# A change to a kernel

A Trainium2 kernel in raw Bass. Each change is traced through the code before it is run; then its result is given, and at the end why.

## The inputs

From the reference program:

~~~python
D_MODEL = 1024
BATCH = 1
SEQ = 1024
DEPTH = 1
GRID_W = 64
CTX_LEN = 256
RET_HEADS = 4
RET_DV = D_MODEL // (2 * RET_HEADS)
RET_DK = RET_DV // 2
HG_HEADS = 4
HG_DV = D_MODEL // (2 * HG_HEADS)
HG_DK = HG_DV
RET_QK_W = RET_HEADS * RET_DK
RET_V_W = RET_HEADS * RET_DV
HG_K_W = HG_HEADS * HG_DK
HG_V_W = HG_HEADS * HG_DV
PROJ_WIDTHS = (RET_QK_W, RET_QK_W, RET_V_W, RET_V_W, HG_K_W, HG_K_W, HG_K_W, HG_V_W, HG_V_W)
PROJ_W = sum(PROJ_WIDTHS)
CHUNK = 64
ROPE_BASE = 10000.0
EPS = 1e-6
N_EXPERTS = 32
TOP_K = 4
D_FF = D_MODEL
SWIGLU_LIMIT = 7.0
SWIGLU_ALPHA = 1.702
MOE_BLOCK = 128
kernel_name = "hybrid_retention_hgrn2_moe_dit"
_drawn_inputs = setup_inputs
def setup_inputs(seed: int = 0) -> dict:
    key = jax.random.key(seed)
    ks = jax.random.split(key, 20)
    f32 = jnp.float32
    sd = D_MODEL ** -0.5
    nrm = lambda k, s: jax.random.normal(k, s, f32)
    return {
        "x": nrm(ks[0], (BATCH, SEQ, D_MODEL)),
        "c": nrm(ks[1], (BATCH, D_MODEL)),
        "ctx": nrm(ks[2], (BATCH, CTX_LEN, D_MODEL)),
        "c_ctx": nrm(ks[3], (D_MODEL,)),
        "w_ada": nrm(ks[4], (DEPTH, D_MODEL, 6 * D_MODEL)) * sd,
        "b_ada": nrm(ks[5], (DEPTH, 6 * D_MODEL)) * 0.02,
        "norm_mix_w": 1.0 + 0.02 * nrm(ks[6], (DEPTH, D_MODEL)),
        "norm_ffn_w": 1.0 + 0.02 * nrm(ks[7], (DEPTH, D_MODEL)),
        "w_in": nrm(ks[8], (DEPTH, D_MODEL, PROJ_W)) * sd,
        "w_out": nrm(ks[9], (DEPTH, D_MODEL, D_MODEL)) * sd,
        "hg_lb": nrm(ks[10], (DEPTH + 1, 2, HG_K_W)) * 0.5,
        "hg_norm_w": 1.0 + 0.02 * nrm(ks[11], (DEPTH, HG_DV)),
        "router_w": nrm(ks[12], (DEPTH, D_MODEL, N_EXPERTS)) * sd,
        "router_b": nrm(ks[13], (DEPTH, N_EXPERTS)) * 0.01,
        "w1": nrm(ks[14], (DEPTH, N_EXPERTS, D_MODEL, 2 * D_FF)) * sd,
        "b1": nrm(ks[15], (DEPTH, N_EXPERTS, 2 * D_FF)) * 0.02,
        "w2": nrm(ks[16], (DEPTH, N_EXPERTS, D_FF, D_MODEL)) * (D_FF ** -0.5),
        "b2": nrm(ks[17], (DEPTH, N_EXPERTS, D_MODEL)) * 0.02,
        "norm_final_w": 1.0 + 0.02 * nrm(ks[18], (D_MODEL,)),
    }
def setup_inputs(seed=0):
    import zlib
    import numpy as np
    out = dict(_drawn_inputs(seed))
    spreads = {}
    factors = {'hg_lb': 2.714,
     'hg_norm_w': 2.982,
     'router_b': 2.855,
     'b1': 6.587,
     'b2': 8.0,
     'norm_final_w': 2.874}
    for name, (base, spread) in spreads.items():
        noise = np.random.default_rng([zlib.crc32(name.encode()), seed]).standard_normal(out[name].shape)
        drawn = base * np.exp(spread * noise) if base else spread * noise
        out[name] = jnp.asarray(drawn.astype(out[name].dtype))
    for name, factor in factors.items():
        out[name] = (out[name] * factor).astype(out[name].dtype)
    return out
~~~

## The kernel

This version passes the check below. Parts that the changes do not touch are left out, as marked.

~~~python
from contextlib import ExitStack
from itertools import accumulate
import numpy as np
import concourse.bass as bass
from concourse import mybir
F32 = mybir.dt.float32
F32R = mybir.dt.float32r
U32 = mybir.dt.uint32
I32 = mybir.dt.int32
ALU = mybir.AluOpType
ACT = mybir.ActivationFunctionType
AX = mybir.AxisListType
P = 128
D = 1024
KT = D // P
CTX, SEQ = 256, 1024
CT, LT = CTX // P, SEQ // P
NT = CT + LT
N = CTX + SEQ
HEADS = 4
# ... lines 21 to 23 left out
NE = 32
TOPK = 4
EPS = 1e-6
CAP = 256
# ... lines 28 to 38 left out
def constants():
# ... lines 40 to 66 left out
    offsets = np.stack([SEQ + q.reshape(-1, P).T, np.zeros((P, CAP // P))], 2).reshape(P, -1)
    out["first_list"] = np.concatenate([np.tile(q[None], (P, 1)), out["tokens"] - SEQ, offsets], 1).astype(f)
# ... lines 69 to 77 left out
    def __init__(self, engine, sem, base=0):
        self.engine, self.sem, self.base, self.n = engine, sem, base, 0
# ... lines 80 to 88 left out
class Machine:
    def __init__(self, nc, ctx):
        self.nc, self.ctx, self.sem_ctx, self.sems = nc, ctx, ctx, []
    def sb(self, name, shape, dt=F32):
        return self.ctx.enter_context(self.nc.sbuf_tensor(name, shape, dt))
    def sb_twice(self, name, shape):
        at = -(-self.nc.sbuf_base // 32) * 32
        x = self.sb(name, shape)
        return x, self.nc.alloc_sbuf_tensor_at(name + "_r", shape, F32R, offset=at)
    def ps(self, name, shape=(P, 512), dt=F32):
        return self.ctx.enter_context(self.nc.psum_tensor(name, list(shape), dt))
    def sem(self, name):
        self.sems.append(self.sem_ctx.enter_context(self.nc.semaphore(name)))
        return self.sems[-1]
# ... lines 103 to 111 left out
def modulate(nc, m, dram, keep):
    with ExitStack() as ctx:
# ... lines 114 to 155 left out
        ident = keep["ident"]
        block = ctx.enter_context(nc.Block())
        @block.sync
        def _(sp):
# ... lines 160 to 181 left out
        def _(act):
# ... lines 183 to 207 left out
        def _(v):
# ... lines 209 to 253 left out
        def _(pe):
# ... lines 255 to 292 left out
    at = h * P + (O_ZF, O_ZB, O_HQ)[i]
# ... lines 294 to 297 left out
def hgrn2(nc, m, dram, keep):
    with ExitStack() as ctx:
# ... lines 300 to 305 left out
        NF, FB = len(FINE), 2 * FINE[0]
# ... lines 307 to 311 left out
        slots, slots_r, uT, ulo, uhi, ident = keep["slots"], keep["slots_r"], keep["uT"], keep["uT_r"], keep["uhi"], keep["ident"]
        AN = CTX + HN
        at = lambda name, size, offset, dt=F32R: nc.alloc_sbuf_tensor_at(name, [P, size], dt, offset=offset)
# ... lines 315 to 344 left out
        picked = t.sb("h_picked", [P, NF, FB])
# ... lines 346 to 371 left out
        pj = [t.ps(f"h_pj{i}") for i in range(2)]
        ps = [t.ps(f"h_ps{i}") for i in range(4)]
        po = t.ps("h_po")
# ... lines 375 to 380 left out
        S = {x: t.sem("h_" + x) for x in names}
# ... lines 382 to 430 left out
        def _(sp):
# ... lines 432 to 504 left out
        def _(pe):
# ... lines 506 to 560 left out
            def early_rows(x):
                if x < 2:
                    pe.wait_ge(S["q_ready"], 2 * HEADS - 1 + x)
# ... lines 564 to 587 left out
            def updates(h):
                pe.wait_ge(S["picked"], 2 * LT * h)
# ... lines 590 to 599 left out
            def scores(h, j):
                half, i = divmod(j, HT)
                out = ps[j % 4]
                if j >= 4:
                    pe.wait_ge(S["picked"], 2 * (LT * h + j - 3))
# ... lines 605 to 621 left out
            def output(h, j):
# ... lines 623 to 626 left out
                pe.wait_ge(S["picked"], 2 * n + 1)
# ... lines 628 to 631 left out
                pe.matmul(po[:, at], st[j % 2][:], val[:, CT + j, :], start=True, stop=False)
                for d in range(2):
                    pe.matmul(po[:, at], qdec[d][:, j * P:(j + 1) * P], state[d][:, j, :], start=False, stop=False)
                for a in range(0, P, FB):
# ... lines 636 to 641 stand in the diff
            values(1, (2,))
            for x in range(2, FIRST_ROWS):
                values(x, (0, 1, 2))
# ... lines 645 to 662 left out
            for h in range(HEADS):
# ... lines 664 to 683 left out
                    if j >= HT + 2:
                        output(h, j - 2)
                if more:
# ... lines 687 to 702 stand in the diff
                j = 0 if x < 2 else 1 if x < 6 else 2
                tok = slice(x * P, (x + 1) * P)
                act.wait_ge(keep["u_ready"], KT * (j + 1))
                act.activation(uhi[:, :, tok], uT[:, :, tok], ACT.Copy).then_inc(S["u_high"], 1)
            def high_values(half):
                act.wait_ge(keep["hv_w_in"][half], 16)
                act.activation(vhi[half][:], slots[2 + half][:], ACT.Copy).then_inc(S["vw_high"], 1)
            def high_chunk(n):
                act.wait_ge(w_in[n % 2], 16 * (n // 2 + 1))
                act.activation(Whi[n % 2], W[n % 2], ACT.Copy).then_inc(S["cw_high"], 1)
            def high_gates(pair):
                act.wait_ge(gw_in[pair], 16)
                act.activation(g_hi[pair][:], g_raw[pair][:], ACT.Copy).then_inc(S["gw_high"], 1)
            def high_early(half):
                act.wait_ge(keep["p_w_in"][half], 16)
                act.wait_ge(S["u_done"], 6 * HEADS)
                act.activation(early_hi[half][:], slots[half][:], ACT.Copy).then_inc(S["early_high"], 1)
            def value(x):
# ... lines 721 to 723 left out
                act.activation(vout[x % 4][:], ps[x % 4][:], ACT.Copy).then_inc(S["v_copied"], 1)
            def output_gate(x):
# ... lines 726 to 728 left out
                act.activation(gout[x % 2][:], gate_bank(x)[:, 0:PAIR], ACT.Copy).then_inc(S["g_copied"], 1)
            def copy_z(h, i):
# ... lines 731 to 738 left out
                act.activation(to, pj[i % 2][:, 0:z - a], ACT.Copy).then_inc(S["z_copied"], 1)
            def logs(h):
# ... lines 741 to 748 left out
                for d in range(2):
                    act.wait_ge(S["z_sig"], 4 * h + 2 * d + 2)
                    for (x, _), (to, _), (ahead, _) in zip(key_pieces(h, d), cum_pieces(h), ahead_pieces(h)):
                        act.activation(ahead[:, :, 1:STEP] if d else to, tiles(x) if d else x, ACT.Ln, scale=bound[:, h, d, 1:2], bias=bound[:, h, d, 0:1]).then_inc(S["logf"], 1)
# ... lines 753 to 777 left out
            def query_sig(h, j):
# ... lines 779 to 783 left out
                act.activation(q[:, j * 512:(j + 1) * 512], pj[j][:], ACT.Tanh, scale=0.5).then_inc(S["q_sig"], 1)
            def turned_keys(h, n):
# ... lines 786 to 789 left out
                act.activation(ktok[d][:, 4 * g:4 * g + m_, :], tb[n % 2][:, 0:m_ * P].rearrange("p (i n) -> p i n", i=m_), ACT.Copy).then_inc(S["ktok_ready"], 1)
            def gate_sig(h):
# ... lines 792 to 795 left out
                act.activation(gate_tanh(h), gate_row, ACT.Tanh, scale=0.5).then_inc(S["g_tanh"], 1)
                act.wait_ge(S["g_tanh"], h + 1)
                act.activation(gate_tanh(h), gate_tanh(h), ACT.Copy, scale=0.5, bias=0.5).then_inc(S["g_sig"], 1)
            def early_rows(x):
# ... lines 800 to 807 left out
                act.activation(keep["rqk"][:, row_of(x), :], pj[x % 2][:], ACT.Copy).then_inc(S["rows_taken"], 1)
# ... lines 809 to 835 left out
            def roots(h, half):
                act.wait_ge(S["o_done"], LT * h + (half + 1) * HT)
                act.wait_ge(S["o_ready"], LT * h)
                for j in range(half * HT, half * HT + HT):
                    if h or j:
                        act.wait_ge(S["squared"], LT * h + j)
                    act.activation(sq[:], po[:, (j % HT) * P:(j % HT + 1) * P], ACT.Square, accum_out=ms[:, j:j + 1]).then_inc(S["squared"], 1)
# ... lines 843 to 931 left out
        def _(g):
# ... lines 933 to 976 left out
        def _(v):
# ... lines 978 to 1021 left out
                v.scalar_tensor_tensor(q[:, at], q[:, at], 1.0, pj[j][:], ALU.add, ALU.mult).then_inc(S["q_ready"], 1)
# ... lines 1023 to 1052 left out
            def states(h, d):
# ... lines 1054 to 1059 left out
                U = lambda i: ups[3 * d + i // 4][:, (i % 4) * P:(i % 4 + 1) * P]
# ... lines 1061 to 1068 left out
            def pick(h, j):
# ... lines 1070 to 1075 left out
                v.tensor_tensor(st[j % 2][:], ps[j % 4][:, 0:P], far[:], ALU.mult).then_inc(S["picked"], 1)
                v.tensor_tensor(picked[:], ps[j % 4][:, P:P + NF * FB].rearrange("p (r n) -> p r n", r=NF), masks[:], ALU.mult).then_inc(S["picked"], 1)
                v.wait_ge(S["picked"], 2 * n + 2)
                v.tensor_reduce(near[j % 2][:], picked[:].rearrange("p r n -> p n r"), AX.X, ALU.add).then_inc(S["st_ready"], 1)
            def finish(h, half):
                v.wait_ge(S["root_ready"], 2 * h + half + 1)
                v.wait_ge(S["gate_ready"], h + 1)
                for j in range(half * HT, half * HT + HT):
                    v.scalar_tensor_tensor(gate[:, j, :], po[:, (j % HT) * P:(j % HT + 1) * P], ms[:, j:j + 1], gate[:, j, :], ALU.mult, ALU.mult).then_inc(S["o_ready"], 1)
# ... lines 1085 to 1170 left out
def project_retention(nc, m, dram, keep):
    with ExitStack() as ctx:
# ... lines 1173 to 1187 left out
        S = {x: t.sem("p_" + x) for x in names}
# ... lines 1189 to 1192 left out
        acc = keep["rg"][:].rearrange("p i n -> p (i n)")
# ... lines 1194 to 1200 left out
        def _(sp):
# ... lines 1202 to 1227 left out
        def _(g):
            t.clear_stale(g)
        @block.tensor
        def _(pe):
# ... lines 1232 to 1238 stand in the diff
                    if n == 1 and i == 6:
                        pe.wait_ge(S["row_set"], 1)
                        pe.wait_ge(S["ada_added"], CHUNKS)
                        for j in range(KT):
                            mm = pe.matmul(prow[0:KT, :], row_of[:, j, :], acc[:, j * 512:(j + 1) * 512], start=(j == 0), stop=(j == KT - 1))
# ... lines 1244 to 1247 left out
                    for k in range(KT):
                        s = (2 * n + k // KH) % SLOTS
                        if n and i == first and k % KH == 0:
                            if n == 1:
                                keep_warm(6)
# ... lines 1253 to 1259 left out
        def _(act):
            def high(n, half):
                i = (2 * n + half) % SLOTS
                act.wait_ge(w_in[i], 16 * ((2 * n + half) // SLOTS + 1))
                act.activation(whi[i][:], slots[i][:], ACT.Copy).then_inc(S["w_high"], 1)
            for n, (to, first, end) in enumerate(JOBS):
                if n == 2:
                    act.wait_ge(S["row_summed"], 1)
                for i in range(first, end):
# ... lines 1269 to 1274 left out
                    if n < 2:
                        act.activation(to[:, i - first, :], pb[x % 4][:], ACT.Copy).then_inc(S["taken"], 1)
# ... lines 1277 to 1279 left out
        def _(v):
# ... lines 1281 to 1334 left out
def retention(nc, m, dram, keep):
    with ExitStack() as ctx:
# ... lines 1337 to 1350 left out
        pu = [t.ps(f"r_pu{i}") for i in range(3)]
        ps = t.ps("r_ps")
        po = [t.ps(f"r_po{i}") for i in range(2)]
        names = """rows_in power_set dve kd_ready qk_turned qT_ready kT_ready qdT_ready
        u_done states_ready s_done st_ready o_done squared mean_ready root_ready o_ready""".split()
        S = {x: t.sem("r_" + x) for x in names}
        o = keep["ret_o"]
        ident = keep["ident"]
# ... lines 1359 to 1362 left out
        def _(sp):
# ... lines 1364 to 1368 left out
        def _(pe):
            def turn_qk(h):
                for g in range(2):
                    pe.wait_ge(S["qT_ready"], 2 * max(0, h - 1) + (g + 1 if h else 0))
                    pe.wait_ge(S["kT_ready"], 2 * max(0, h - 1) + (g + 1 if h else 0))
                    for i in range(4):
                        tt = pe.transpose(tb[g][:, i * P:(i + 1) * P], rqk[:, CT + 4 * g + i, h * P:(h + 1) * P], ident[:])
                    tt.then_inc(S["qk_turned"], 1)
            def updates(h):
                pe.wait_ge(S["kd_ready"], h + 1)
                if h:
                    pe.wait_ge(S["states_ready"], h)
                for g in range(3):
                    for i in range(4 if g < 2 else 2):
                        mm = pe.matmul(pu[g][:, i * P:(i + 1) * P], kd[h % 2][:, 4 * g + i, :], rv[:, 4 * g + i, h * P:(h + 1) * P], start=True, stop=True)
                    mm.then_inc(S["u_done"], 1)
            def scores(h, g):
# ... lines 1386 to 1389 left out
                for i in range(4):
                    mm = pe.matmul(ps[:, i * P:(i + 1) * P], kT[h % 2][:, 4 * g + i, :], qT[h % 2][:, 4 * g + i, :], start=True, stop=True)
                mm.then_inc(S["s_done"], 1)
            def outputs(h, g):
                pe.wait_ge(S["states_ready"], h + 1)
# ... lines 1395 to 1398 left out
                for i in range(4):
                    j = 4 * g + i
                    pe.matmul(po[g][:, i * P:(i + 1) * P], qdT[h % 2][:, j, :], state[h % 2][:, j, :], start=True, stop=False)
                    mm = pe.matmul(po[g][:, i * P:(i + 1) * P], st[h % 2][:, j, :], rv[:, CT + j, h * P:(h + 1) * P], start=False, stop=True)
                mm.then_inc(S["o_done"], 1)
# ... lines 1404 to 1426 stand in the diff
                g.wait_ge(S["qT_ready"], 2 * h + k + 1)
                if h >= 2:
                    g.wait_ge(S["o_done"], 2 * (h - 2) + k + 1)
                at = slice(4 * k, 4 * k + 4)
                for b in range(2):
                    g.wait_ge(S["qdT_ready"], 4 * h + 2 * k + b)
                    row = rows[:, b, h].unsqueeze(1).to_broadcast((RDK, 4, P))
# ... lines 1434 to 1456 left out
        def _(act):
# ... lines 1458 to 1465 left out
            def turned_qk(h):
                for g in range(2):
# ... lines 1468 to 1471 left out
                    act.activation(qT[h % 2][:, 4 * g:4 * g + 4, :], tb[g][0:RDK, :].rearrange("p (i n) -> p i n", i=4), ACT.Copy).then_inc(S["qT_ready"], 1)
                    act.activation(kT[h % 2][:, 4 * g:4 * g + 4, :], tb[g][RDK:, :].rearrange("p (i n) -> p i n", i=4), ACT.Copy).then_inc(S["kT_ready"], 1)
            def roots(h, g):
# ... lines 1475 to 1477 left out
                for i in range(4):
# ... lines 1479 to 1481 left out
                    act.activation(sq[:], po[g][:, i * P:(i + 1) * P], ACT.Square, accum_out=ms[h % 2][:, j:j + 1]).then_inc(S["squared"], 1)
# ... lines 1483 to 1497 left out
        def _(v):
            c = Steps(v, S["dve"])
            def states(h):
# ... lines 1501 to 1504 left out
                U = lambda b, i: pu[i // 4][b * RDK:(b + 1) * RDK, (i % 4) * P:(i % 4 + 1) * P]
# ... lines 1506 to 1516 left out
                v.sem_inc(S["states_ready"], 1)
            def masked(h, g):
# ... lines 1519 to 1521 left out
                v.tensor_tensor(st[h % 2][:, 4 * g:4 * g + 4, :], ps[:].rearrange("p (i n) -> p i n", i=4), decay[:, h].unsqueeze(1).to_broadcast((P, 4, P)), ALU.mult).then_inc(S["st_ready"], 1)
            def finish(h, g):
                v.wait_ge(S["root_ready"], 2 * h + g + 1)
                for j in range(4 * g, 4 * g + 4):
                    v.scalar_tensor_tensor(o[:, h, j, :], po[g][:, (j % 4) * P:(j % 4 + 1) * P], ms[h % 2][:, j:j + 1], gate[:, j, h * P:(h + 1) * P], ALU.mult, ALU.mult).then_inc(S["o_ready"], 1)
# ... lines 1527 to 1537 left out
def route(nc, m, dram, keep):
    with ExitStack() as ctx:
# ... lines 1540 to 1542 left out
        scale, shift = t.sb("o_scale", [P, D]), t.sb("o_shift", [P, D])
# ... lines 1544 to 1552 left out
        NB = CAP // P
        mhi = [nc.alloc_sbuf_tensor_at(f"o_mhi{j}", [P, KT, P], F32R, offset=keep["xg_at"][j]) for j in range(2)]
# ... lines 1555 to 1568 left out
        top = t.sb("o_top", [P, LT, 8])
        topi = t.sb("o_topi", [P, LT, 8], U32)
# ... lines 1571 to 1585 left out
        desti = t.sb("o_desti", [P, LT * TOPK], U32)
# ... lines 1587 to 1591 left out
        tb = [t.ps(f"o_tb{i}") for i in range(2)]
        py = [t.ps(f"o_py{j}", [P, 2, 512]) for j in range(2)]
        small, pb = t.ps("o_small"), t.ps("o_pb")
        pl, pp = small[:, 0:2 * P], small[:, 2 * P:]
# ... lines 1596 to 1602 stand in the diff
        zeroed bias_in bias_high bias_ready first_high b1_in b1_turned
        b2_in b2_scaled b2_high b2_ready gates_ready gates_turned gates_high gates_low shared_done sum_part sum_ready
        gate_kept first_hot xg_set listed list_made""".split()
        S = {n: t.sem("o_" + n) for n in names}
# ... lines 1607 to 1609 left out
        ident = keep["ident"]
# ... lines 1611 to 1614 left out
        assert nc.sbuf_base <= keep["top"]
# ... lines 1616 to 1618 left out
        def _(sp):
# ... lines 1620 to 1623 left out
            for n, dst in enumerate((g1, shift, scale)):
                sp.dma_start(dst[:], dram["ada_rows"][:, n * D:(n + 1) * D].to_broadcast((P, D))).then_inc(S["const_in"], 16)
            sp.dma_start(fw[:], dram["norm_ffn_w"].to_broadcast((P, D))).then_inc(S["const_in"], 16)
# ... lines 1627 to 1629 left out
            sp.dma_start(rb[:], dram["router_b"].to_broadcast((P, NE))).then_inc(S["const_in"], 16)
# ... lines 1631 to 1633 left out
            sp.dma_start(first[:], dram["first_list"]).then_inc(S["const_in"], 16)
# ... lines 1635 to 1639 left out
            sp.dma_start(g2rows[:], dram["ada_rows"][:, 3 * D:].to_broadcast((P, D))).then_inc(S["b2_in"], 16)
# ... lines 1641 to 1657 left out
            sp.wait_ge(S["y_done"], LT + 1)
# ... lines 1659 to 1669 left out
        def _(pe):
# ... lines 1671 to 1680 left out
            def project_out(i):
# ... lines 1682 to 1698 left out
                mm.then_inc(S["y_done"], 1)
            def project_last(i):
                pe.wait_ge(S["h_ready"], i - 1)
                for n in range(2):
# ... lines 1703 to 1714 left out
                    mm.then_inc(S["y_done"], 1)
# ... lines 1716 to 1741 left out
            def turn_gates(i):
                pe.wait_ge(S["gates_ready"], i + 1)
                pe.wait_ge(S["sum_ready"], min(i, LT - 3))
                pe.transpose(pg(i), gates4[i % 2][:].rearrange("p g e -> p (g e)"), ident[:]).then_inc(S["gates_turned"], 1)
# ... lines 1746 to 1755 left out
            def first_list(tiles):
                pe.wait_ge(S["first_hot"], 2 * tiles[-1] + 2)
                pe.wait_ge(S["gate_kept"], tiles[-1] + 1)
                if tiles[0] == 0:
                    pe.wait_ge(S["vT_ready"], 2 * LT)
                for i in tiles:
                    for b in range(NB):
                        mm = pe.matmul(listed[:, b, :], first_hot[:, i, b * P:(b + 1) * P], first_pair[:, i, :], start=(i == 0 and b == 0), stop=(i == LT - 1), skip_group_check=True)
                if tiles[-1] == LT - 1:
                    mm.then_inc(S["listed"], 1)
# ... lines 1766 to 1772 stand in the diff
                    if i == 0:
                        keep_warm(14, 1)
                    turn_merged(i + 1)
# ... lines 1776 to 1788 left out
            keep_warm(7)
            places(LT - 2)
            last_rows(LT - 3)
# ... lines 1792 to 1803 stand in the diff
            pe.wait_ge(S["unit_step"], 1)
            pe.matmul(pl[0:NE, 0:1], earlier[0:NE, 0:NE], n_parts[:], start=True, stop=True).then_inc(S["counted"], 1)
            last_rows(LT - 1)
# ... lines 1807 to 1809 left out
            pe.wait_ge(S["list_made"], 2)
            for i in range(4):
# ... lines 1812 to 1818 stand in the diff
                for n in range(2):
                    act.wait_ge(S["m_turned"], 2 * i + n + 1)
                    act.activation(mhi[i % 2][:, 4 * n:4 * n + 4, :], tb[n][:].rearrange("p (k n) -> p k n", k=4), ACT.Copy).then_inc(S["mhi_ready"], 1)
            def root(i):
# ... lines 1823 to 1827 left out
                act.activation(ms[i % 2][:], ms[i % 2][:], ACT.Sqrt, scale=1.0 / D, bias=eps[:]).then_inc(S["root_ready"], 1)
# ... lines 1829 to 1831 left out
            def turned_rows(i):
                for n in range(2):
                    act.wait_ge(S["v_turned"], 2 * i + n + 1)
                    act.wait_ge(S["logits_done"], i)
                    act.activation(vT[:, 4 * n:4 * n + 4, :], tb[n][:].rearrange("p (k n) -> p k n", k=4), ACT.Copy).then_inc(S["vT_ready"], 1)
            act.wait_ge(S["set"], 3)
            for j in range(SLOTS):
                act.wait_ge(keep["w_out_in"][j], 16)
                act.activation(whi[j][:], raw[j][:], ACT.Copy).then_inc(S["whi_made"], 1)
                if j == 0:
                    high_rows(0)
            def high_gates(i):
                act.wait_ge(S["gates_turned"], i + 1)
                act.wait_ge(S["shared_done"], 2 * max(0, i - 1))
                act.activation(gT[i % 2][:], pg(i), ACT.Copy).then_inc(S["gates_high"], 1)
            for i in range(LT):
# ... lines 1848 to 1855 left out
                if i == 2:
                    act.wait_ge(S["b2_scaled"], 1)
                    act.activation(b2rows[:], b2raw[:], ACT.Copy).then_inc(S["b2_high"], 1)
                if i == LT - 1:
                    act.activation(warm[:], eps[:], ACT.Sqrt)
                if i == 2:
                    act.wait_ge(S["bias_in"], 16 * 2)
                    act.activation(bias[:], yo[:].rearrange("p b n -> p (b n)"), ACT.Copy).then_inc(S["bias_high"], 1)
                if i:
                    turned_rows(i - 1)
            high_gates(LT - 3)
# ... lines 1867 to 1872 stand in the diff
            act.wait_ge(S["y_done"], LT + 1)
            for i in range(RING - 1):
                act.wait_ge(keep["w_in"][i], 16)
                act.activation(whi[i][:], raw[i][:], ACT.Copy).then_inc(S["first_high"], 1)
            act.wait_ge(S["first_high"], RING - 1)
        @block.vector
        def _(v):
# ... lines 1880 to 1885 left out
            def residual(i):
                h = x[i % XS]
                v.wait_ge(S["y_done"], i + 1)
# ... lines 1889 to 1893 left out
            def residual_last(i):
# ... lines 1895 to 1897 left out
                for n in range(2):
                    at = slice(n * 512, (n + 1) * 512)
                    v.wait_ge(S["y_done"], i + n + 1)
# ... lines 1901 to 1915 left out
            def choose(i):
# ... lines 1917 to 1921 left out
                v.tensor_tensor(ex[:, i, :], top[:, i, 0:TOPK], top[:, i, 0:1].to_broadcast((P, TOPK)), ALU.subtract).then_inc(S["top_ready"], 1)
# ... lines 1923 to 1941 left out
            def gates_by_expert(i):
# ... lines 1943 to 1948 left out
                v.tensor_copy(gates4[i % 2][:], gate_of[:].unsqueeze(1).to_broadcast((P, 4, NE))).then_inc(S["gates_ready"], 1)
# ... lines 1950 to 2024 left out
            c.link(v.tensor_tensor(more[:, 1, :], cnt[:, 0:1].to_broadcast((NE, PARTS)), begin, ALU.subtract))
            c.link(v.tensor_scalar(more[:, 0, :], more[:, 1, :], 0.0, None, ALU.is_gt))
            c.link(v.memset(more[0:1, 0, 0:1], 1.0))
# ... lines 2028 to 2034 stand in the diff
            v.wait_ge(S["unit_step"], 1)
            v.wait_ge(S["counted"], 2)
            c.link(v.tensor_copy(cnt[:, 1:2], pl[0:NE, 0:1]))
            c.link(v.tensor_tensor(more[:, 2, :], cnt[:, 1:2].to_broadcast((NE, PARTS)), iota[:, 0:PARTS], ALU.add))
# ... lines 2039 to 2063 left out
        def _(g):
            t.clear_stale(g)
            def first_places(i):
                g.tensor_scalar(first_hot[:, i, :], first[:, 0:CAP], place[:, i, 0:1], sel[:, i, 0:1], ALU.is_equal, ALU.mult).then_inc(S["first_hot"], 1)
                g.tensor_tensor(first_pair[:, i, 0:1], first[:, CAP + i:CAP + i + 1], place[:, i, 0:1], ALU.subtract).then_inc(S["first_hot"], 1)
            g.wait_ge(keep["emptied"], 32)
            g.wait_ge(S["const_in"], 16 * NCONST)
# ... lines 2071 to 2078 stand in the diff
                    g.wait_ge(S["dest_ready"], n // TOPK + 1)
                    if n // TOPK >= LT - 2:
                        first_places(n // TOPK)
                    g.wait_ge(S["pairs_ready"], n // TOPK + 1)
                g.indirect_dma_start(dram["lists"], bass.IndirectOffsetOnAxis(ap=desti[:, n:n + 1], axis=0),
                                     pairs[:, n // TOPK, n % TOPK, :], None).then_inc(S["scattered"], 16)
            g.wait_ge(S["list_made"], 2)
            g.wait_ge(S["xg_set"], NB)
            for j in range(2):
                g.wait_ge(v_out[j], 16 * LT // 2)
            for b in range(NB):
                g.indirect_dma_start(xg[b][:], None, dram["v_rows"], bass.IndirectOffsetOnAxis(ap=idx_next[:, b:b + 1], axis=0),
                                     bounds_check=SEQ - 1, oob_is_err=False).then_inc(gath[b], 16)
            g.wait_ge(S["scattered"], 16 * TOPK * LT)
def resident(nc, keep):
    at = SBUF_TOP
    for name, tiles in (("rqk", NT), ("rv", NT), ("rg", LT)):
        at -= 4 * tiles * HEADS * P
        keep[name + "_at"] = at
        keep[name] = nc.alloc_sbuf_tensor_at(name, [P, tiles, HEADS * P], F32, offset=at)
    for name, shape in (("decay", [P, HEADS, P]), ("dcol", [P, HEADS, 5])):
        at -= -(-4 * shape[1] * shape[2] // 32) * 32
        keep[name] = nc.alloc_sbuf_tensor_at(name, shape, F32, offset=at)
    keep["ret_top"] = at
def shared(nc, keep):
    at = SBUF_TOP
    def top(name, shape, dt=F32):
        nonlocal at
        at -= 4 * int(np.prod(shape[1:]))
        return nc.alloc_sbuf_tensor_at(name, shape, dt, offset=at)
    keep["whi"] = [top(f"whi{i}", [P, WSLOT], F32R) for i in range(RING)]
    keep["yo"] = top("yo", [P, CAP // P, D])
# ... lines 2111 to 2117 stand in the diff
    if i < 8:
        col = (i // 2 % 2) * D + (i // 4) * 512
        w = w[:, i % 2 * (KT // 2):(i % 2 + 1) * (KT // 2), col:col + 512]
        to = raw[:].rearrange("p (k n) -> p k n", k=KT // 2)
    else:
        w = w[:, 2 * (i - 8):2 * (i - 8) + 2, :]
        to = raw[:].rearrange("p (k n) -> p k n", k=2)
    sp.dma_start(to, w).then_inc(keep["w_in"][i], 16)
def experts(nc, m, dram, keep):
    with ExitStack() as ctx:
        t = Machine(nc, ctx).stage(keep)
        NB = CAP // P
# ... lines 2130 to 2136 left out
        lists, lists_in = keep["lists"], keep["lists_in"]
        xhi, xlo = t.sb("e_xhi", [P, KT, CAP], F32R), t.sb("e_xlo", [P, KT, CAP], F32R)
        ahi, alo = t.sb("e_ahi", [P, KT, CAP], F32R), t.sb("e_alo", [P, KT, CAP], F32R)
        xg = keep["xg"]
        glu, sig = t.sb("e_glu", [P, NB, 512]), t.sb("e_sig", [P, NB, 512])
        lin = t.sb("e_lin", [P, NB, 512])
        bcol = t.sb("e_bcol", [P, 2 * KT])
        g2 = t.sb("e_g2", [P, D])
        spark = t.sb("e_spark", [1, 1])
        ms, power = t.sb("e_ms", [P, LT + NB]), t.sb("e_power", [P, LT])
# ... lines 2147 to 2153 stand in the diff
        tb = [t.ps(f"e_tb{i}") for i in range(2)]
        names = """const_in bcol_ready mid_ready next_ready now_ready pick_ready gates_ready whi_made wlo_made
        piece_done glu_ready lin_ready mix_ready sig_made act_ready turned hi_made lo_made y_taken scattered
        g_passed a_passed s_passed v_passed power_set row_added squared mean_ready rooted row_ready row_out last_ready last_out""".split()
        S = {n: t.sem("e_" + n) for n in names}
        total_in = [t.sem(f"e_total_in{i}") for i in range(LT)]
        gath = keep["gath"]
        ident, U, own = keep["ident"], keep["units"], keep["own"]
        assert nc.sbuf_base <= keep["top"]
# ... lines 2163 to 2178 left out
        def by_column(tile):
            return tile[:].rearrange("p b n -> p (b n)").rearrange("p (c n) -> p c n", n=CAP)
        @block.sync
        def _(sp):
            n_units = units_of(sp)
            before_last = sp.snap(sp.value_load(U[0:1, 2 * UNITS + 1:2 * UNITS + 2], min_val=1, max_val=UNITS - 2))
            sp.dma_start(g2[:], dram["ada_rows"][:, 3 * D:].to_broadcast((P, D))).then_inc(S["const_in"], 16)
# ... lines 2186 to 2200 left out
            sp.dma_start(raw[3][:, 0:D], dram["norm_final_w"].rearrange("(a n) -> a n", a=1).to_broadcast((P, D))).then_inc(keep["nw_in"], 16)
            sp.wait_ge(S["scattered"], before_last * (16 * NB))
# ... lines 2203 to 2216 left out
        def _(g):
            def load_lists(u):
                at = g.value_load(U[0:1, bass.ds(u + 3 * UNITS, 1)], min_val=0, max_val=NE * SEQ - CAP)
                g.dma_start(lists[:], dram["lists"][bass.ds(at, CAP), :].rearrange("(b p) c -> p b c", p=P)).then_inc(lists_in, 16)
            def gather(b):
                g.indirect_dma_start(xg[b][:], None, dram["v_rows"], bass.IndirectOffsetOnAxis(ap=idx_next[:, b:b + 1], axis=0),
                                     bounds_check=SEQ - 1, oob_is_err=False).then_inc(gath[b], 16)
            def last_sum(b):
                g.indirect_dma_start(xg[b][:], None, dram["sum"], bass.IndirectOffsetOnAxis(ap=idx_mid[:, b:b + 1], axis=0),
                                     bounds_check=SEQ - 1, oob_is_err=False).then_inc(gath[b], 16)
# ... lines 2227 to 2235 left out
            def rows_free(u):
                g.wait_ge(S["turned"], u * GROUPS + (FIRST + 2))
                for b in range(NB):
                    g.wait_ge(gath[b], u * 16 + 16)
# ... lines 2240 to 2242 left out
            with g.Fori(0, before_last) as u:
# ... lines 2244 to 2252 left out
                g.wait_ge(S["scattered"], u * (16 * NB))
# ... lines 2254 to 2269 left out
            g.wait_ge(S["scattered"], before_last * (16 * NB))
            alone(g, S["g_passed"])
            for b in range(NB):
# ... lines 2273 to 2276 left out
            root(3, LT, LT + NB)
            g.wait_ge(S["row_out"], 16 * LT)
            for b in range(NB):
                g.wait_ge(S["last_ready"], b + 1)
                last_store(b)
            for b in range(NB):
                g.wait_ge(gath[b], n_units * 16 + 16)
            alone(g, S["g_passed"])
            g.wait_ge(S["last_out"], 16 * NB)
# ... lines 2286 to 2291 left out
        def _(pe):
            n_units = units_of(pe)
            def turn(src, at, bank):
# ... lines 2295 to 2307 stand in the diff
                def body(nb):
                    def bank_free(g):
                        pe.wait_ge(S["lo_made"], base + (AFTER[nb][g - 2] if g >= 2 else 0))
                    def turn_rows(b, r, g):
                        bank_free(g)
                        turn(xg[b], r, g % 2).then_inc(S["turned"], TURN_STEP[nb][g])
# ... lines 2314 to 2322 left out
                    def products(i, b):
                        out = acc[ACC_OF[i // 2]]
# ... lines 2325 to 2379 left out
                    if nb == 2:
                        pe.wait_ge(gath[1], u * 16 + 16)
# ... lines 2382 to 2401 left out
                    pe.wait_ge(gath[0], u * 16 + 32)
# ... lines 2403 to 2409 left out
        def _(act):
            act.sem_inc(S["whi_made"], RING - 1)
            n_units = units_of(act)
            def high(i, u):
                act.wait_ge(w_in[i % PIECES], (u + i // PIECES) * 16 + 16)
                act.wait_ge(S["piece_done"], u * PIECES + max(0, i - RING + 1))
                act.activation(whi[i % RING][:], raw[i % PIECES][:], ACT.Copy).then_inc(S["whi_made"], 1)
            def high_part(to, k4, b, g, count, step):
                act.wait_ge(S["turned"], count)
                act.activation(to[:, 4 * k4:4 * k4 + 4, b * P:(b + 1) * P], tb[g % 2][:].rearrange("p (k n) -> p k n", k=4), ACT.Copy).then_inc(S["hi_made"], step)
            for r in range(FIRST):
                high_part(xhi, r, 0, r, r + 1, 1)
            with act.Fori(0, n_units) as u:
                cnt = count_of(act, u)
                base = u * GROUPS + FIRST
                def body(nb):
                    def part(to, k4, b, g):
                        high_part(to, k4, b, g, base + TURNED[nb][g], STEP[nb][g])
                    def act_part(hf):
# ... lines 2429 to 2431 left out
                        else:
                            act.wait_ge(S["act_ready"], u * 2 + (hf + 1))
                            act.activation(ahi[:, 4 * hf:4 * hf + 4, :], by_column(lin), ACT.Copy).then_inc(S["hi_made"], STEP[nb][g])
                    def sigmoid(hf):
                        act.wait_ge(S["glu_ready"], u * 2 + (hf + 1))
                        act.wait_ge(S["act_ready"], u * 2 + hf)
                        act.activation(sig[:, 0:nb], glu[:, 0:nb], ACT.Sigmoid, scale=1.702).then_inc(S["sig_made"], 1)
                    act.wait_ge(S["a_passed"], u)
                    act.activation(spark[:], ident[0:1, 0:1], ACT.Sigmoid).then_inc(S["a_passed"], 1)
# ... lines 2441 to 2472 left out
        def _(v):
# ... lines 2474 to 2477 left out
            def next_index(loads):
                v.wait_ge(lists_in, loads)
                v.tensor_copy(idx_next[:], lists[:, :, 0]).then_inc(S["next_ready"], 1)
# ... lines 2481 to 2484 left out
            def pick(u):
                v.tensor_copy(pick1[0:2 * NE], own[0:2 * NE, bass.ds(u, 1)].to_broadcast((2 * NE, P))).then_inc(S["pick_ready"], 1)
# ... lines 2487 to 2495 left out
            with v.Fori(0, n_units) as u:
# ... lines 2497 to 2501 left out
                v.tensor_copy(gate_mid[:], lists[:, :, 1]).then_inc(S["gates_ready"], 1)
                v.tensor_copy(idx_mid[:], idx_next[:]).then_inc(S["mid_ready"], 1)
                def body(nb):
# ... lines 2505 to 2520 left out
                    def gated(hf):
# ... lines 2522 to 2526 left out
                        v.tensor_scalar(glu[:, 0:nb], acc[ACC_OF[2 * hf]][:, 0:nb], LIMIT, None, ALU.min).then_inc(S["glu_ready"], 1)
                    def linear(hf):
# ... lines 2529 to 2534 left out
                        else:
                            v.tensor_scalar(l_, acc[ACC_OF[2 * hf + 1]][:, 0:nb], LIMIT, -LIMIT, ALU.min, ALU.max).then_inc(S["lin_ready"], 1)
# ... lines 2537 to 2558 left out
                    for b in range(NB):
                        v.wait_ge(gath[b], u * 16 + 16)
# ... lines 2561 to 2577 left out
                    v.wait_ge(S["scattered"], u * (16 * NB))
# ... lines 2579 to 2587 left out
            for b in range(NB):
                v.wait_ge(gath[b], n_units * 16 + 16)
                v.wait_ge(S["y_taken"], n_units * 2)
                alone(v, S["v_passed"])
                v.tensor_tensor(xg[b][:], yo[:, b, :], xg[b][:], ALU.add).then_inc(S["row_added"], 1)
# ... lines 2593 to 2598 left out
            for b in range(NB):
                v.scalar_tensor_tensor(xg[b][:], xg[b][:], ms[:, LT + b:LT + b + 1], nw, ALU.mult, ALU.mult).then_inc(S["last_ready"], 1)
IN = ["x", "c", "ctx", "c_ctx", "w_ada", "b_ada", "norm_mix_w", "norm_ffn_w", "w_in", "w_out", "hg_lb",
      "hg_norm_w", "router_w", "router_b", "w1", "b1", "w2", "b2", "norm_final_w"]
def build(nc, dram, stages=99):
    with ExitStack() as ctx:
# ... lines 2605 to 2607 left out
        dram["sum"] = nc.dram_tensor("sum", [SEQ + CAP, D], F32, kind="Internal").ap()
        dram["lists"] = nc.dram_tensor("lists", [NE * SEQ, 2], F32, kind="Internal").ap()
# ... lines 2610 to 2613 left out
        keep = dict(
# ... lines 2615 to 2618 left out
            ident=m.sb("ident", [P, P]), const_in=m.sem("const_in"),
# ... lines 2620 to 2628 left out
                hgrn2(nc, m, dram, keep)
            if stages >= 2:
                project_retention(nc, m, dram, keep)
        keep["units"] = m.sb("units", [1, 4 * UNITS], I32)
# ... lines 2633 to 2639 stand in the diff
            keep["hg_o"] = t.sb("hg_o", [P, LT, HEADS * P])
            if stages >= 2:
                retention(nc, m, dram, keep)
# ... lines 2643 to 2661 left out
~~~

## The check

Each version is built for the chip and then run in the instruction-level simulator with its race detector on. The run must end, and the outputs must be finite and agree with the reference within bounds. A version can fail by a data race, a semaphore race, a deadlock, NaN or inf, wrong values, a read of memory that it has not written, or a refusal by the build. The simulator fills memory that was never written with NaN and refuses most reads of bytes that still belong to an earlier tile.

## Change 1, to the kernel above

~~~diff
--- before.py
+++ after.py
@@ -636,6 +636,10 @@
                     b = slice(a, a + FB)
                     mm = pe.matmul(po[b, at], near[j % 2][b, :], val[b, CT + j, :], start=False, stop=True)
                 mm.then_inc(S["o_done"], 1)
+            def keep_warm(bank, n):
+                for _ in range(n):
+                    pe.matmul(bank[:, 0:P], ident[:], ident[:], start=True, stop=True)
+            keep_warm(ps[3], 14)
             values(0, (0, 1))
             values(1, (0, 1))
             values(0, (2,))
@@ -687,16 +691,23 @@
                     queries(h + 1, 1)
                 for j in range(LT - 2, LT):
                     output(h, j)
+                pe.wait_ge(S["picked"], 2 * LT * (h + 1))
                 if more:
                     for n in range(6):
                         turn_keys(h + 1, n)
+                        if n in (0, 3):
+                            keep_warm(ps[0], 10 if n == 0 else 5)
                     updates(h + 1)
                     if h + 2 < HEADS:
                         gates_of_keys(h + 2, 0)
                         gates_of_keys(h + 2, 1)
                     else:
+                        pe.wait_ge(S["q_ready"], 2 * HEADS - 1)
+                        keep_warm(pj[0], 30)
                         for x in range(EARLY_FIRST):
                             early_rows(x)
+                else:
+                    keep_warm(ps[0], 16)
         @block.scalar
         def _(act):
             def high_rows(x):
@@ -1232,7 +1243,6 @@
             def keep_warm(n):
                 for _ in range(n):
                     pe.matmul(prow[:, 0:P], keep["ident"][:], keep["ident"][:], start=True, stop=True)
-            keep_warm(18)
             for n, (_, first, end) in enumerate(JOBS):
                 for i in range(first, end):
                     x = BASE[n] + i - first
@@ -1404,23 +1414,23 @@
             def keep_warm(bank, n):
                 for _ in range(n):
                     pe.matmul(bank[:, 0:P], ident[:], ident[:], start=True, stop=True)
-            keep_warm(pu[0], 6)
             turn_qk(0)
-            keep_warm(pu[0], 10)
             updates(0)
             scores(0, 0)
             for h in range(HEADS):
                 more = h + 1 < HEADS
-                if h == 0:
-                    keep_warm(po[0], 6)
                 if more:
                     turn_qk(h + 1)
+                    if h == 0:
+                        keep_warm(po[0], 12)
                     updates(h + 1)
                 scores(h, 1)
                 outputs(h, 0)
                 outputs(h, 1)
                 if more:
                     scores(h + 1, 0)
+            pe.wait_ge(S["states_ready"], HEADS)
+            keep_warm(pu[0], 14)
         @block.gpsimd
         def _(g):
             def decayed_queries(h, k):
@@ -1596,7 +1606,7 @@
         pg = lambda i: (pb if i < LT - 1 else tb[1])[:, 0:P]
         rows_bank = lambda i: py[(i + LT) % 2]
         listed = tb[0][:, 0:2 * NB].rearrange("p (b c) -> p b c", c=2)
-        xg, lists, idx_next, gath = keep["xg"], keep["lists"], keep["idx_next"], keep["gath"]
+        xg, lists, idx_next, gath = keep["xg"], keep["lists"], keep["idx_next"][:, 0:CAP // P], keep["gath"]
         names = """rw_in late_in const_in dve set whi_made wlo_made m_turned mhi_ready mlo_ready y_done h_ready squared root_ready v_ready
         v_turned vT_ready logits_done lg_ready top_ready exped sel_ready placed_done pairs_ready
         dest_ready scattered seen_ready counted unit_step units_done
@@ -1766,7 +1776,6 @@
             def keep_warm(n, bank=LT % 2):
                 for _ in range(n):
                     pe.matmul(py[bank][:, 0, 0:P], ident[:], ident[:], start=True, stop=True)
-            keep_warm(12, 1)
             turn_merged(0)
             for i in range(LT):
                 if i + 1 < LT:
@@ -1792,12 +1801,14 @@
             keep_warm(8)
             logits(LT - 1)
             turn_gates(LT - 2)
-            first_list(range(LT - 1))
+            first_list(range(0, 3))
             places(LT - 1)
+            first_list(range(3, 5))
             pe.wait_ge(S["seen_ready"], 1 + LT)
             pe.wait_ge(S["lg_ready"], LT)
             pe.wait_ge(S["dest_ready"], LT)
             pe.matmul(pl[0:NE, 0:1], seen[:, LT, :], ones[:, 0:1], start=True, stop=True).then_inc(S["counted"], 1)
+            first_list(range(5, LT - 1))
             turn_gates(LT - 1)
             first_list(range(LT - 1, LT))
             last_rows(LT - 2)
@@ -1812,7 +1823,7 @@
                 tt = pe.transpose(tb[0][:, i * P:(i + 1) * P], b1rows[:, i, :], ident[:])
             tt.then_inc(S["b1_turned"], 1)
             pe.wait_ge(S["sum_ready"], LT - 1)
-            keep_warm(12)
+            keep_warm(6)
         @block.scalar
         def _(act):
             def high_rows(i):
@@ -1867,6 +1878,9 @@
             root(LT - 1)
             exponents(LT - 2)
             turned_rows(LT - 1)
+            act.wait_ge(S["y_done"], LT + 1)
+            for x_ in xg:
+                act.activation(x_[:].rearrange("p (k n) -> p k n", n=P), ident[:].unsqueeze(1).to_broadcast((P, KT, P)), ACT.Copy, scale=0.0).then_inc(S["xg_set"], 1)
             high_gates(LT - 2)
             exponents(LT - 1)
             high_gates(LT - 1)
@@ -2028,7 +2042,7 @@
             v.tensor_reduce(n_parts[:], more[:, 0, :], AX.X, ALU.add).then_inc(S["unit_step"], 1)
             v.wait_ge(S["listed"], 1)
             offsets = first[:, CAP + LT:].rearrange("p (b c) -> p b c", c=2)
-            v.tensor_tensor(idx_next[:], listed[:, :, 0], offsets[:, :, 0], ALU.add).then_inc(S["list_made"], 1)
+            v.tensor_tensor(idx_next, listed[:, :, 0], offsets[:, :, 0], ALU.add).then_inc(S["list_made"], 1)
             v.tensor_tensor(lists[:], listed, offsets, ALU.add).then_inc(S["list_made"], 1)
             low_gates(LT - 1)
             add_last(LT - 2)
@@ -2071,8 +2085,6 @@
             for n in range(LT * TOPK):
                 if n == TOPK * (LT - 2):
                     g.wait_ge(S["y_done"], LT + 1)
-                    for x_ in xg:
-                        g.memset(x_[:], 0.0).then_inc(S["xg_set"], 1)
                     for i in range(LT - 2):
                         first_places(i)
                 if n % TOPK == 0:
@@ -2111,7 +2123,8 @@
     keep["bias"] = top("bias", [P, 2 * D], F32R)
     keep["pick"] = top("pick", [P, P], F32R)
     keep["xg"] = [top(f"xg{i}", [P, D]) for i in range(CAP // P)]
-    keep["xg_at"] = [at + 4 * D * (CAP // P - 1 - i) for i in range(CAP // P)]
+    keep["idx_next"] = top("idx_next", [P, 8], U32)
+    keep["xg_at"] = [at + 32 + 4 * D * (CAP // P - 1 - i) for i in range(CAP // P)]
     keep["top"] = at
 def load_piece(sp, dram, keep, raw, i, e):
     w = (dram["w1"] if i < 8 else dram["w2"])[0][e, :, :].rearrange("a (k p) n -> p (a k) n", p=P)
@@ -2147,7 +2160,7 @@
         square = glu[:].rearrange("p b n -> p (b n)")
         nw = raw[3][:, 0:D]
         total = [raw[SLOTS + i // 2][:, i % 2 * D:(i % 2 + 1) * D] for i in range(LT)]
-        idx_next = keep["idx_next"]
+        idx_next = keep["idx_next"][:, 0:NB]
         idx_mid, gate_mid = t.sb("e_idx_mid", [P, NB], U32), t.sb("e_gate_mid", [P, NB])
         idx_now = t.sb("e_idx_now", [P, NB], U32)
         acc = [t.ps(f"e_acc{i}", [P, NB, 512]) for i in range(3)]
@@ -2295,13 +2308,9 @@
                 for k in range(4):
                     tt = pe.transpose(tb[bank][:, k * P:(k + 1) * P], src[:, (4 * at + k) * P:(4 * at + k + 1) * P], ident[:])
                 return tt
-            def keep_warm(n):
-                for _ in range(n):
-                    pe.matmul(acc[0][:, 0, 0:P], ident[:], ident[:], start=True, stop=True)
             pe.wait_ge(gath[0], 16)
             for r in range(FIRST):
                 turn(xg[0], r, r % 2).then_inc(S["turned"], 1)
-            keep_warm(4)
             with pe.Fori(0, n_units) as u:
                 cnt = count_of(pe, u)
                 base = u * GROUPS + FIRST
@@ -2633,7 +2642,7 @@
         keep["own"] = m.sb("own", [P, UNITS])
         keep["b1T"] = m.sb("b1T", [P, 2 * KT, NE])
         keep["lists"], keep["lists_in"] = m.sb("list_now", [P, CAP // P, 2]), m.sem("lists_in")
-        keep["idx_next"], keep["gath"] = m.sb("idx_next", [P, CAP // P], U32), [m.sem(f"gath{i}") for i in range(CAP // P)]
+        keep["gath"] = [m.sem(f"gath{i}") for i in range(CAP // P)]
         with ExitStack() as mix:
             t = Machine(nc, mix)
             keep["ret_o"] = t.sb("ret_o", [P, HEADS, LT, P])
~~~

### Trace

1. The hunks in order.
- hgrn2, tensor queue: a `keep_warm` is defined and 14 products go to `ps[3]` before `values(0, (0, 1))`.
- hgrn2, end of a head: a wait on `picked`, then warm products to `ps[0]` (10, 5, or 16 on the last head), and 30 to `pj[0]` behind a `q_ready` wait.
- project_retention: `keep_warm(18)` on `prow` goes.
- retention: three warm runs go. 12 products on `po[0]` follow `turn_qk(1)`, and 14 on `pu[0]` close the stage behind `states_ready`.
- route: `idx_next` becomes a slice of an 8-wide tensor, the leading warm run goes, `first_list` is cut into ranges 0-2, 3-4, 5-6 and 7, and the last warm run is 6.
- route: zeroing `xg` moves from Pool memsets to ScalarE copies with `scale=0.0`. The `xg_set` increments move too.
- shared: `idx_next` goes below `xg`, with 32 added in `xg_at`. The `m.sb` allocation goes.
- experts: `idx_next` is sliced and `keep_warm(4)` on `acc[0]` goes.

2. The opening run in hgrn2 reads `ident` and writes `ps[3]`. Is the bank busy? Within the stage it is the first tensor work printed, and `values(3)` writes `ps[3]` later on the same queue. The Trainium skill's tensor engine page says MATMULs start and complete in program order, so a warm product cannot land over a value. `ident` is also used by modulate. Could modulate still be reading this bank? The Block boundary is not printed in full. The printed `t.clear_stale(g)` in later stages and unguarded opening `prow` and `pu[0]` warm runs fit a boundary that orders engines. Some doubt remains for modulate to hgrn2.

3. `pe.wait_ge(S["picked"], 2 * LT * (h + 1))`. Each `pick` gives 2, so head 0 ends at 16, head 1 at 32 and head 3 at 64. The last `pick` of head h has n = 8h+7 and brings 2n+2 = 16(h+1). The wait is met exactly and means both reads of every `ps[j % 4]` are complete. Can it block for ever? `pick` needs the scores, issued before the outputs; `output` for j = 7 already waits for 2n+1, one less. The one remaining increment follows on VectorE with no printed need of later tensor work. It closes.

4. Warm products on `ps[0]` come after `turn_keys(h+1, 0)` and `(h+1, 3)`. Does ScalarE still read a turned bank there? `turned_keys` reads `tb[n % 2]`, whose definition is left out. `updates(h)` itself begins with `pe.wait_ge(S["picked"], 2 * LT * h)`, so the banks of `ps` are guarded at `updates`, after the turns. Four `ps` banks plus two `tb` banks would make the six `ups` banks, with `tb` outside `ps`. Early rows reuse `pj` with printed guards on queries only, which fits `tb` being outside `pj` too. That is an inference, not a printed line. The later `updates(h+1)` comes after the warm writes on the same in-order engine.

5. `keep_warm(pj[0], 30)` runs only at h = 2. Who reads `pj[0]`? The query for head 3, j = 0 is read by ScalarE (`Tanh`) and then by VectorE, which increments `q_ready` to 2*3+1 = 7. The wait is 2*HEADS-1 = 7. `early_rows(0)` waits for 7+0 and writes the same bank next. If `pj` also served as `tb`, head 3's turned keys would have to be copied before `updates(3)` could use them; that wait is in left-out lines. The warm run asks for no more than the write after it on the printed guards. On h = 3, `keep_warm(ps[0], 16)` follows `picked` at 64, and no reader of `ps[0]` remains among the printed lines.

6. The removed runs in project_retention, retention, route and experts wrote only `prow`, `pu[0]`, `py[1]` and `acc[0]`. None incremented a semaphore, and each later group there starts with `start=True` where printed. The 12 products on `po[0]` in retention precede `outputs(0, 0)`, and no reader of `po[0]` exists until `o_done`. The 14 on `pu[0]` wait for `states_ready` 4, the semaphore that lets `updates` overwrite `pu`, and `outputs(3, g)` already waited for 4. Closed.

7. The split of `first_list`. Range 0-2 waits for `first_hot` 6 and `gate_kept` 3, and, since `tiles[0] == 0`, for `vT_ready` 16, which frees `tb[0]`. Range 3-4 waits for 10 and 5, range 5-6 for 14 and 7, the last for 16 and 8. Pool does `first_places` for 0..5, then 6, then 7, two increments each, so the totals name the right tiles.

8. Is the accumulation intact? `start` is set only at i = 0, b = 0; `listed` occupies `tb[0]`, columns 0 to 3. `counted` goes to `pl` in `small`, `turn_gates(7)` to `tb[1]`, and `turn_gates(6)` is earlier in `pb`. `places(7)` by its name and `pp` is in `small`; its body is left out, but it already stood between two parts of this group. The Trainium skill's PSUM page says `first_mm` clears bits only in its own bank, so the sums survive.

9. Deadlock from the new order? `places(7)` is now sooner. `counted` goes before tiles 5-6 and waits for `seen_ready` 9, `lg_ready` 8 and `dest_ready` 8. Those come from logits and places, already issued, not from `listed`. VectorE waits for `listed` only after `unit_step`. Pool needs `dest_ready` 7 for `first_places(6)`, independent of the list products. No cycle shows.

10. The move of the zeroing. ScalarE waits for `y_done` 9. `project_out` gives 7 for tiles 0..6 and `project_last` gives 2, total 9. This stands after `turned_rows(7)`, which needs tile 7 projected anyway, so it cannot block. `xg[j]` shares bytes with `mhi`; the last tensor reads of `mhi` complete before 9. VectorE's reads of it for `mlo` precede `mlo_ready`, on which those products depend.

11. Operands: `xg` as [128, 8, 128] against `ident` broadcast to [128, 8, 128], fp32 SBUF on both sides, read with a zero step. `ident` is finite, so 0.0 times it is 0. A Copy with scale is already used in `gate_sig`. Two increments meet Pool's `g.wait_ge(S["xg_set"], NB)` with NB = 2, before the gathers. The old memset increments are gone, so nothing else raises it. Pool keeps its `y_done` wait.

12. Addresses. `top("idx_next", [P, 8], U32)` takes 4*8 = 32 bytes, so `at` is 32 below `xg[1]`. `xg_at[1]` = at+32 and `xg_at[0]` = at+32+4096, matching the allocations. `top` falls by 32 while the removed 8-byte tensor, padded to 32, frees as much, so the asserts hold. Does something live use those 32 bytes? Both asserts keep stage allocations below `keep["top"]`.

13. `idx_next` is written by VectorE under `list_made` and read by Pool after `list_made` 2. In experts `idx_next[:]` indexes a slice, a form that access patterns allow. Its users read [:, b:b+1] with b below 2, so columns 2 to 7 are never read.

14. No fault is found. The riskiest new access is the ScalarE write of `xg` over `mhi`, closed by `act.wait_ge(S["y_done"], LT + 1)`. Residual doubt lies in the unprinted definition of `tb` beside the `ps[0]` warm runs and in the boundary before the `ps[3]` run. The forecast is a pass.

Verdict before the run: it passes the check (chance of passing: 83 in 100).

### Result

The version passed the check. It also gave the right result on a Trainium2 chip.

## Why change 1 passed

A near version was refused by the build:

~~~text
AssertionError: SBUF tensor idx_next_7041 offset=53072 not aligned to 32
  line 2670, in kernel: build(nc, dram)
  line 2646, in build: keep["idx_next"] = nc.alloc_sbuf_tensor_at("idx_next", [P, CAP // P], U32, offset=list_at + 8 * (CAP // P))
~~~

From that version to this one:

~~~diff
--- before.py
+++ after.py
@@ -1607,5 +1607,5 @@
         rows_bank = lambda i: py[(i + LT) % 2]
         listed = tb[0][:, 0:2 * NB].rearrange("p (b c) -> p b c", c=2)
-        xg, lists, idx_next, gath = keep["xg"], keep["lists"], keep["idx_next"], keep["gath"]
+        xg, lists, idx_next, gath = keep["xg"], keep["lists"], keep["idx_next"][:, 0:CAP // P], keep["gath"]
         names = """rw_in late_in const_in dve set whi_made wlo_made m_turned mhi_ready mlo_ready y_done h_ready squared root_ready v_ready
         v_turned vT_ready logits_done lg_ready top_ready exped sel_ready placed_done pairs_ready
@@ -2043,5 +2043,5 @@
             v.wait_ge(S["listed"], 1)
             offsets = first[:, CAP + LT:].rearrange("p (b c) -> p b c", c=2)
-            v.tensor_tensor(idx_next[:], listed[:, :, 0], offsets[:, :, 0], ALU.add).then_inc(S["list_made"], 1)
+            v.tensor_tensor(idx_next, listed[:, :, 0], offsets[:, :, 0], ALU.add).then_inc(S["list_made"], 1)
             v.tensor_tensor(lists[:], listed, offsets, ALU.add).then_inc(S["list_made"], 1)
             low_gates(LT - 1)
@@ -2124,5 +2124,6 @@
     keep["pick"] = top("pick", [P, P], F32R)
     keep["xg"] = [top(f"xg{i}", [P, D]) for i in range(CAP // P)]
-    keep["xg_at"] = [at + 4 * D * (CAP // P - 1 - i) for i in range(CAP // P)]
+    keep["idx_next"] = top("idx_next", [P, 8], U32)
+    keep["xg_at"] = [at + 32 + 4 * D * (CAP // P - 1 - i) for i in range(CAP // P)]
     keep["top"] = at
 def load_piece(sp, dram, keep, raw, i, e):
@@ -2160,5 +2161,5 @@
         nw = raw[3][:, 0:D]
         total = [raw[SLOTS + i // 2][:, i % 2 * D:(i % 2 + 1) * D] for i in range(LT)]
-        idx_next = keep["idx_next"]
+        idx_next = keep["idx_next"][:, 0:NB]
         idx_mid, gate_mid = t.sb("e_idx_mid", [P, NB], U32), t.sb("e_gate_mid", [P, NB])
         idx_now = t.sb("e_idx_now", [P, NB], U32)
@@ -2641,8 +2642,5 @@
         keep["own"] = m.sb("own", [P, UNITS])
         keep["b1T"] = m.sb("b1T", [P, 2 * KT, NE])
-        list_at = -(-nc.sbuf_base // 32) * 32
-        list_now = m.sb("list_now", [P, CAP // P + 1, 2])
-        keep["lists"], keep["lists_in"] = list_now[:, 0:CAP // P], m.sem("lists_in")
-        keep["idx_next"] = nc.alloc_sbuf_tensor_at("idx_next", [P, CAP // P], U32, offset=list_at + 8 * (CAP // P))
+        keep["lists"], keep["lists_in"] = m.sb("list_now", [P, CAP // P, 2]), m.sem("lists_in")
         keep["gath"] = [m.sem(f"gath{i}") for i in range(CAP // P)]
         with ExitStack() as mix:
~~~

The near version placed `idx_next` at `list_at + 8 * (CAP // P)`. `CAP // P` is 2, so that is 16 bytes past a 32-byte boundary: 53072 = 53056 + 16. The build refused it with `offset=53072 not aligned to 32`. The deciding rule is the builder's 32-byte alignment of SBUF tensors, stated by the message. The Trainium skill's SBUF page asks only for element alignment of an operand, which 53072 meets for a 4-byte dtype, so the rule is the builder's.

The passing version uses `keep["idx_next"] = top("idx_next", [P, 8], U32)`. `top` subtracts 4 * 8 = 32 bytes, so an aligned `at` stays aligned, where two columns would have moved it by 8. The spare six columns are cut off by the `[:, 0:CAP // P]` and `[:, 0:NB]` slices, so gathers and copies keep their two columns.

The tensor lies under `xg`, so `at + 32 + 4 * D * (CAP // P - 1 - i)` keeps each `xg_at` on its own `xg` tensor: at + 4128 for i = 0 and at + 32 for i = 1. `mhi`, placed by those offsets, keeps both its overlay and its alignment. `keep["top"]` falls too, and the route and experts asserts hold their scratch below it.

For the moved zeroing, ScalarE's `act.wait_ge(S["y_done"], LT + 1)` keeps `xg` writes behind the last product that reads `mhi`.

The trace in hindsight. The forecast was right. Step 12 came nearest: it recounted 32 bytes and both `xg_at` offsets, but never asked whether the new offset keeps the builder's 32-byte alignment, the point where the near version broke. Step 7 closed the list split from printed waits. Step 10 closed the moved zeroing from the printed `y_done` wait, but what it says of VectorE's reads for `mlo` rests on left-out lines.

Step 6 is false where it says the removed runs "wrote only `prow`, `pu[0]`, `py[1]` and `acc[0]`": the removed `keep_warm(po[0], 6)` in retention wrote `po[0]`. Step 13 is too narrow where it says the users of `idx_next` read [:, b:b+1]: `v.tensor_copy(idx_mid[:], idx_next[:])` reads the whole two-column slice. Columns 2 to 7 are still never read, because of the `[:, 0:NB]` slice.

Steps 2, 4 and 5 leaned on the unprinted stage boundary and the unprinted `tb`, and step 8 on the body of `places`. The pass settles those doubts for the simulator, and the chip's right result shows no harm there.

To carry over. When a small tensor moves to a hand-computed SBUF offset, check that the offset is a multiple of the 32 bytes the builder demands, and that offsets derived from the same running address, such as `xg_at`, shift by exactly the bytes inserted.
